# A change to a kernel

A Trainium2 kernel in Tile. Each change is traced through the code before it is run; then its result is given, and at the end why.

## The inputs

From the reference program:

~~~python
D_MODEL = 2048
BATCH = 1
SEQ = 256
DEPTH = 1
DEC_BATCH = 8
DEC_SEQ = 8
PAST_LEN = 1024
PAGE_SIZE = 128
D_CONV = D_MODEL // 2
CONV_WIDTH = 3
HEAD_DIM = 64
N_HEADS = (D_MODEL // 2) // HEAD_DIM
N_KV_HEADS = N_HEADS // 4
GROUP = N_HEADS // N_KV_HEADS
D_ATTN = N_HEADS * HEAD_DIM
D_KV = N_KV_HEADS * HEAD_DIM
WINDOW = 128
NUM_BUCKETS = 32
MAX_DISTANCE = 128
D_FF = -(-8 * D_MODEL // (3 * 256)) * 256
EPS = 1e-6
SPLIT_SIZES = (D_CONV, D_CONV, D_CONV, D_ATTN, D_KV, D_KV, D_MODEL, D_MODEL)
D_IN_PROJ = 3 * D_CONV + D_ATTN + 2 * D_KV + 2 * D_MODEL
kernel_name = 'hybrid_shortconv_swa_sink_decoder_step'
_drawn_inputs = setup_inputs
def setup_inputs(seed: int = 0) -> dict:
    key = jax.random.key(seed)
    ks = jax.random.split(key, 20)
    f32 = jnp.float32
    wc = min(WINDOW, PAST_LEN)
    def nrm(k, shape, scale):
        return jax.random.normal(k, shape, f32) * scale
    return {
        'x_prompt': nrm(ks[0], (BATCH, SEQ, D_MODEL), 1.0),
        'x_sample': nrm(ks[1], (DEC_BATCH, DEC_SEQ, D_MODEL), 1.0),
        'cache_k': nrm(ks[2], (DEPTH, DEC_BATCH, wc, N_KV_HEADS, HEAD_DIM), 1.0),
        'cache_v': nrm(ks[3], (DEPTH, DEC_BATCH, wc, N_KV_HEADS, HEAD_DIM), 1.0),
        'state_conv': nrm(ks[4], (DEPTH, DEC_BATCH, CONV_WIDTH - 1, D_CONV), 1.0),
        'rel_bias': nrm(ks[5], (NUM_BUCKETS, N_HEADS), 0.5),
        'w_in': nrm(ks[6], (DEPTH, D_MODEL, D_IN_PROJ), D_MODEL ** -0.5),
        'w_conv': nrm(ks[7], (DEPTH, CONV_WIDTH, D_CONV), CONV_WIDTH ** -0.5),
        'w_conv_out': nrm(ks[8], (DEPTH, D_CONV, D_MODEL), D_CONV ** -0.5),
        'sinks': nrm(ks[9], (DEPTH, N_HEADS), 0.5),
        'w_attn_out': nrm(ks[10], (DEPTH, D_ATTN, D_MODEL), D_ATTN ** -0.5),
        'w_o': nrm(ks[11], (DEPTH, D_MODEL, D_MODEL), D_MODEL ** -0.5),
        'g_mix': 1.0 + nrm(ks[12], (DEPTH, D_MODEL), 0.02),
        'g_ffn': 1.0 + nrm(ks[13], (DEPTH, D_MODEL), 0.02),
        'w_gate': nrm(ks[14], (DEPTH, D_MODEL, D_FF), D_MODEL ** -0.5),
        'w_up': nrm(ks[15], (DEPTH, D_MODEL, D_FF), D_MODEL ** -0.5),
        'w_down': nrm(ks[16], (DEPTH, D_FF, D_MODEL), D_FF ** -0.5),
        'g_final': 1.0 + nrm(ks[17], (D_MODEL,), 0.02),
    }
def setup_inputs(seed=0):
    import zlib
    import numpy as np
    out = dict(_drawn_inputs(seed))
    spreads = {}
    factors = {'sinks': 8.0, 'g_ffn': 4.149, 'g_final': 2.825}
    for name, (base, spread) in spreads.items():
        noise = np.random.default_rng([zlib.crc32(name.encode()), seed]).standard_normal(out[name].shape)
        drawn = base * np.exp(spread * noise) if base else spread * noise
        out[name] = __import__('jax').numpy.asarray(drawn.astype(out[name].dtype))
    for name, factor in factors.items():
        out[name] = (out[name] * factor).astype(out[name].dtype)
    return out
~~~

## The kernel

This version passes the check below. Parts that the changes do not touch are left out, as marked.

~~~python
import math
from contextlib import ExitStack
import concourse.bass as bass
import concourse.tile as tile
from concourse import mybir
from concourse._compat import with_exitstack
F32 = mybir.dt.float32
F32R = mybir.dt.float32r
AF = mybir.ActivationFunctionType
ALU = mybir.AluOpType
AX = mybir.AxisListType
PSUM = bass.MemoryType.PSUM
D = 2048
TP, NB, TS = 256, 8, 8
T = TP + NB * TS
DC = 1024
NH, NKV, HD, GRP = 16, 4, 64, 4
DKV = NKV * HD
WIN = 128
NBK = 32
FF = 5632
EPS = 1e-6
NEG = -1.0e30
P = 128
KC = D // P
CW = 256
KT = 4
O_B, O_C, O_H, O_Q = 0, DC, 2 * DC, 3 * DC
O_GC = O_Q + NH * HD
O_GA = O_GC + D
EL = 384
VX = 16 + KC * T
LAG = 3
VW = 16
E0 = D - 512
TR = T - P
NS = 5
JS = T // NS
NP = 8
JT = T // NP
JR = P // NP
JM = 2 * JT - JR
XB = [1] * 4 + [2] * 6
LEAD_X, LEAD_C, LEAD_A, LEAD_M, LEAD_F, LEAD_L = 16, 8, 8, 24, 40, 48
TOK = [(0, 128), (128, 128), (256, 64)]
@with_exitstack
def hybrid_layer(ctx: ExitStack, tc: tile.TileContext, a: dict, o: list):
    nc = tc.nc
    y_0, y_r, nk_p, nv_p, nk_s, nv_s, ncv = o
    w_in, w_kv, w_co, w_ao, w_o, w_g, w_u, w_d = (
        a[n] for n in ("w_in", "w_kv", "w_conv_out", "w_attn_out", "w_o", "w_gate", "w_up", "w_down")
    )
    cst = ctx.enter_context(tc.tile_pool(name="cst", bufs=1))
    wp = ctx.enter_context(tc.tile_pool(name="wp", bufs=3))
    wk = ctx.enter_context(tc.tile_pool(name="wk", bufs=2))
    acc = ctx.enter_context(tc.tile_pool(name="acc", bufs=4, space=PSUM))
    aux_p = ExitStack()
    aux = [aux_p.enter_context(tc.tile_pool(name="aux", bufs=4, space=PSUM))]
    dr = ctx.enter_context(tc.tile_pool(name="dr", bufs=1, space=bass.MemoryType.DRAM))
    def ps_acc(name):
        return acc.tile([P, 512], F32, tag="acc", name=name)
    def ps_aux(name):
        return aux[0].tile([P, 512], F32, tag="aux", name=name)
    uid = [0]
    def u(s):
        uid[0] += 1
        return f"{s}_{uid[0]}"
    def after(*marks):
        es = ExitStack()
        for m in marks:
            es.enter_context(tc.issue_after(m.ins))
        return es
    UL = TP + 2 + NB * (TS + 2)
    def tmp(tag, name):
        return wk.tile([P, UL], F32, tag=tag, name=u(name))
    def raw_tile():
        return wp.tile([P, KT, CW], F32, tag="wraw", name=u("wraw"), bufs=4)
    def placed(ap):
        return ap.rearrange("p (s j) -> p s j", s=NP)
    def turns(ap):
        return ap.rearrange("p s (i b) -> p i s b", b=4)
    def fives(ap):
        return ap.rearrange("p (s j) -> p s j", s=NS)
    def rows_in(flat, lead, step, at):
        def row(k):
            return fives(flat[:, lead:lead + NS * step])[:, :, at(k):at(k) + JS]
        return row
    def row_tiles(pool, names, n, lead, tags=None):
        step = n * JS + 16
        size = -(-(lead + NS * step) // JS) * JS
        tiles = [pool.tile([P, size], F32R, tag=t, name=n_) for n_, t in zip(names, tags or names)]
        return [rows_in(t, lead, step, lambda k: k * JS) for t in tiles]
    def part_tiles():
        hi = wp.tile([P, KT, CW], F32R, tag="whi", name=u("whi"), bufs=3)
        lo = wp.tile([P, KT, CW], F32R, tag="wlo", name=u("wlo"), bufs=3)
        return hi, lo
    def split_to(hi, lo, src):
        last["hi"] = nc.scalar.activation(hi, src, AF.Copy)
        last["lo"] = nc.vector.tensor_sub(lo, src, hi.bitcast(F32))
    def load_cols(w, k0, n, c0, behind=()):
        raw = raw_tile()
        mark["load"] = nc.sync.dma_start(raw[:, :n, :], w[c0 // CW, :, k0:k0 + n, :])
        hi, lo = part_tiles()
        with after(*behind):
            split_to(hi[:, :n, :], lo[:, :n, :], raw[:, :n, :])
        return hi, lo
# ... lines 107 to 109 left out
    last = {}
    def tick():
        if side_work[0] is not None:
            with after(*last.values()):
                next(side_work[0], None)
    def passes(order, end):
        seq, low = [], []
        for k, c in order:
            if end and low and low[-1][1] != c:
                seq, low = seq + low, []
            seq += [(k, c, 0), (k, c, 1)]
            low.append((k, c, 2))
            if len(low) > LAG:
                seq.append(low.pop(0))
        return seq + low
    def product(load, nk, xh, xl, name, tiles=None, loaded=None):
        ps = [ps_acc(u(name)) for _ in range(2)]
        k0 = 0
        for n in tiles or [min(KT, nk - k) for k in range(0, nk, KT)]:
            hi, lo = load(k0, n)
            if loaded:
                loaded()
            order = [(k, c) for k in range(n) for c in range(2)]
            if k0 + n == nk:
                order.sort(key=lambda kc: kc[1])
            for k, c, i in passes(order, k0 + n == nk):
                kc = k0 + k
                w, x = ((hi, xh), (hi, xl), (lo, xh))[i]
                last["mm"] = nc.tensor.matmul(
                    turns(fives(ps[c][:, :T])), w[:, k, c * P:(c + 1) * P], turns(x(kc)),
                    start=(kc == 0 and i == 0), stop=(kc == nk - 1 and i == 2),
                )
            k0 += n
            while pending:
                with after(last["lo"], last["mm"]):
                    pending.pop(0)()
            tick()
        return ps
    def two_parts(src, tags=("ta", "tb")):
        n = src.shape[-1]
        hi, lo = (wk.tile([P, UL], F32R, tag=t, name=u("part"))[:, :n] for t in tags)
        nc.scalar.activation(hi, src, AF.Copy)
        nc.vector.tensor_sub(lo, src, hi.bitcast(F32))
        return hi, lo
    def nudge(rows, weights, n):
        x, w = (bass.AP(r.tensor, r.offset, [list(r.ap[0]), [1, m]]) for r, m in ((rows(0), n), (weights(0), P)))
        nc.tensor.matmul(ps_aux(u("nudge"))[:, :n], w, x, start=True, stop=True)
    def over_partitions(out, parts):
        for i, x in enumerate(parts):
            nc.tensor.matmul(out, ones_r, x, start=i == 0, stop=i == 1)
    def flip(ap):
        *rest, (step, n) = ap.ap
        return bass.AP(ap.tensor, ap.offset + (n - 1) * step, [*rest, (-step, n)])
    ident = cst.tile([P, P], F32, name="ident")
    ones = cst.tile([P, 1], F32, name="ones")
    ones_r = cst.tile([P, P], F32R, name="ones_r")
    nc.vector.memset(ones, 1.0)
    nc.vector.tensor_copy(ones_r, ones.to_broadcast([P, P]))
    st_sb = cst.tile([P, 8, 2 * NB], F32, name="st_sb")
    sink_bc = cst.tile([P, NH], F32, name="sink_bc")
    nsink = cst.tile([P, NH], F32, name="nsink")
    sink_s = cst.tile([P, 1], F32, name="sink_s")
    bias_s = cst.tile([P, WIN + TS], F32, name="bias_s")
    blk = cst.tile([64, NB], F32, name="blk")
    rb = cst.tile([P, T], F32, name="rb")
    rbsq = cst.tile([P, T], F32, name="rbsq")
    rbq = cst.tile([P, T], F32, name="rbq")
    def rstd_of(ss, shape, name, pool, out=None):
        v = pool.tile(shape, F32, tag=f"rs_v{shape[1]}", name=u(name))
        nc.vector.tensor_scalar(v, ss, 1.0 / D, EPS, op0=ALU.mult, op1=ALU.add)
        return inv_root(v, shape, name, pool, out)
    def inv_root(v, shape, name, pool, out=None):
        s = pool.tile(shape, F32, tag=f"rs_s{shape[1]}", name=u(name))
        r = pool.tile(shape, F32, tag=f"rs_r{shape[1]}", name=u(name))
        last["root"] = nc.scalar.activation(s, v, AF.Sqrt)
        nc.vector.reciprocal(r, s)
        nc.vector.scalar_tensor_tensor(s, r, -0.5, r, op0=ALU.mult, op1=ALU.mult)
        nc.vector.tensor_mul(s, s, v)
        out = r if out is None else out
        last["inv"] = nc.vector.scalar_tensor_tensor(out, s, 1.5, r, op0=ALU.add, op1=ALU.mult)
        return out
    def sum_root(ss, shape, name, pool):
        v, s, r = (pool.tile(shape, F32, name=name + x) for x in "vsr")
        nc.scalar.activation(s, ss, AF.Sqrt, bias=eps, scale=1.0 / D)
        nc.scalar.activation(v, ss, AF.Identity, bias=eps, scale=1.0 / D)
        nc.vector.reciprocal(r, s)
        nc.vector.scalar_tensor_tensor(s, r, -0.5, r, op0=ALU.mult, op1=ALU.mult)
        nc.vector.tensor_mul(s, s, v)
        nc.vector.scalar_tensor_tensor(r, s, 1.5, r, op0=ALU.add, op1=ALU.mult)
        return r
    xp = ctx.enter_context(tc.tile_pool(name="xp", bufs=1))
    xh, xl = row_tiles(xp, ("xh_t", "xl_t"), KC, LEAD_X, ("xh", "xl"))
    xv = xp.tile([P, VX + 56], F32, name="xv")
    g_mix, g_ffn, wcv, g_fin = xv[:, 0:VW], xv[:, VX:VX + 16], xv[:, VX + 16:VX + 40], xv[:, VX + 40:]
    hT = xv[:, VW:VX].rearrange("p (k t) -> p k t", k=KC)
    e_scr = dr.tile([NH, EL], F32, name="e_scr")
    def in_pair(c0, name, **kw):
        return product(lambda k0, n: load_cols(w_in, k0, n, c0), KC, xh, xl, name, **kw)
    zp = ExitStack()
    zz = zp.enter_context(tc.tile_pool(name="zz", bufs=1, side="right"))
    qs = zz.tile([P, 2, NB, GRP * TS], F32, name="qs")
    kT = zz.tile([P, 2, T], F32, name="kT")
    vT = zz.tile([P, 2, T], F32, name="vT")
    vn = [zz.tile([P, DKV], F32, name=f"vn{t}") for t in range(3)]
    xacc = zz.tile([P, T], F32, name="xacc")
    rel = zz.tile([NBK, NH], F32, name="rel")
    oh = zz.tile([NBK, WIN], F32, name="oh")
    rel_r = zz.tile([NBK, 2, NH], F32R, name="rel_r")
    oh_r = zz.tile([NBK, WIN], F32R, name="oh_r")
    sp = ExitStack()
    st = sp.enter_context(tc.tile_pool(name="st", bufs=1))
    def x_load(i, eng=nc.sync):
        c0, c1 = (VW + sum(XB[:j]) * T if 0 < j < len(XB) else j and VX + 56 for j in (i, i + 1))
        return eng.dma_start(xv[:, c0:c1], a["x_v"][:, c0:c1])
    x_load(0)
    first_w = wp.tile([P, KT // 2, 2 * DKV], F32, tag="wraw", name="first_w", bufs=4)
    nc.scalar.dma_start(first_w[:, 0, 0:CW], w_kv[0, :, 0, 0:CW])
    nc.sync.dma_start(first_w[:, 0, CW:], w_kv[0, :, 0, CW:])
    behind = x_load(1, nc.scalar)
    first_root = st.tile([P, 1], F32, name="first_root")
# ... lines 230 to 233 left out
    )
    wm = ps_aux("wm")
    one = lambda n: nc.const_aps.tensor(1.0, [P, n], mybir.dt.bfloat16)
    for n in [CW] * 15 + [P] * 7:
        nc.tensor.matmul(wm[:, :n], one(P), one(n), start=True, stop=True)
    def x_prep(kc):
        if kc == 0:
            m1 = nc.vector.tensor_scalar(xh(kc), fives(hT[:, kc, :]), g_mix[:, kc:kc + 1], None, op0=ALU.mult)
        else:
            m1 = nc.scalar.activation(xh(kc), fives(hT[:, kc, :]), AF.Copy, scale=g_mix[:, kc:kc + 1])
        m2 = nc.vector.scalar_tensor_tensor(
            xl(kc), fives(hT[:, kc, :]), g_mix[:, kc:kc + 1], xh(kc).bitcast(F32),
            op0=ALU.mult, op1=ALU.subtract,
        )
        mark[kc] = (m1, m2)
    CK = 2 * DKV
    pairs = {0: first_w}
    def load_kv(k0, n):
        if k0 - k0 % 2 not in pairs:
            pairs[k0] = wp.tile([P, KT // 2, CK], F32, tag="wraw", name=u("wraw"), bufs=4)
        raw = pairs[k0 - k0 % 2][:, k0 % 2:]
# ... lines 255 to 259 left out
        hi = wp.tile([P, KT // 2, CK], F32R, tag="whi", name=u("whi"), bufs=3)
        lo = wp.tile([P, KT // 2, CK], F32R, tag="wlo", name=u("wlo"), bufs=3)
# ... lines 262 to 265 left out
                last["lo"] = nc.vector.tensor_sub(lo[:, 0, :], raw[:, 0, :], hi[:, 0, :].bitcast(F32))
# ... lines 267 to 272 left out
    def kv_product(tiles, x_after):
        ps = [ps_acc(u("kv")) for _ in range(4)]
        k0 = 0
        x_prep(0)
        for i, n in enumerate(tiles):
# ... lines 278 to 290 left out
            for k, c, m in seq:
# ... lines 292 to 296 left out
                w, x = ((hi, xh), (hi, xl), (lo, xh))[m]
                last["mm"] = nc.tensor.matmul(
                    turns(fives(ps[c][:, :T])), w[:, k, c * P:(c + 1) * P], turns(x(kc)),
                    start=(kc == 0 and m == 0), stop=(kc == KC - 1 and m == 2),
                )
            k0 += n
# ... lines 303 to 306 left out
    gate = st.tile([P, 1], F32, name="gate")
    def small_loads():
        behind = nc.gpsimd.tensor_copy(gate, xh(7)[:, 0, 0:1].bitcast(F32))
        with after(behind):
            nc.gpsimd.dma_start(rel, a["rel_bias"])
            nc.gpsimd.dma_start(oh, a["c_onehot"])
            nc.gpsimd.dma_start(sink_bc, sk[0].partition_broadcast(P))
            nc.gpsimd.dma_start(sink_s, bass.AP(sk.tensor, sk.offset, [[1, NH], [0, TS], [1, 1]]))
            nc.gpsimd.dma_start(st_sb, a["state_t"])
            nc.gpsimd.dma_start(blk, a["c_block"])
    def squares(*chunks):
        for k in chunks:
            t = tmp("t" + "abcd"[k % 4], "sq")[:, :T] if k else xacc
            nc.scalar.activation(t, hT[:, k, :], AF.Square)
            if k:
                nc.vector.tensor_add(xacc, xacc, t)
    def start_rest():
        yield
# ... lines 325 to 338 left out
    for _ in side_work[0]:
        pass
    for c in range(2):
        nc.scalar.activation(kT[:, c, :], ps_kv[c][:, :T], AF.Copy)
    for c in range(2):
        nc.scalar.activation(vT[:, c, :], ps_kv[2 + c][:, :T], AF.Copy)
    sp.close()
    class spare:
        @staticmethod
        def tile(shape, dtype, tag, name):
            return tmp({"v": "tb", "s": "tc", "r": "td"}[tag[3]], name)[:, :shape[1]]
    def first_norm():
        squares(12, 13, 14, 15)
        nc.vector.tensor_scalar(nsink, sink_bc, -1.0, None, op0=ALU.mult)
        e_sb = pr.tile([P, 2, 2 * WIN], F32, tag="w", name="e_sb", bufs=1).rearrange("p g k -> p (g k)")[:NH, :EL]
        nc.vector.memset(e_sb, NEG)
        parts = two_parts(xacc)
        nc.vector.tensor_copy(oh_r, oh)
        nc.scalar.activation(rel_r[:, 0], rel, AF.Copy)
        nc.vector.tensor_sub(rel_r[:, 1], rel, rel_r[:, 0].bitcast(F32))
        yield
        prb, pe_ = ps_aux("prb"), ps_aux("pe_")
        for i in range(2):
            nc.tensor.matmul(pe_[:NH, :WIN], rel_r[:, i], oh_r, start=i == 0, stop=i == 1)
        over_partitions(prb[:, :T], parts)
        rstd_of(prb[:, :T], [P, T], "r1", spare, out=rb)
        nc.vector.tensor_scalar(rbq, rb, HD ** -0.5, None, op0=ALU.mult)
        for z in (vT, kT):
            for c in range(2):
                nc.vector.tensor_mul(z[:, c, :], z[:, c, :], rb)
        nc.vector.tensor_mul(rbsq, rb, rb)
        nc.vector.tensor_copy(e_sb[:, WIN - 1:2 * WIN - 1], pe_[:NH, :WIN])
        nc.gpsimd.dma_start(e_scr, e_sb)
        nc.gpsimd.dma_start(
            bias_s, bass.AP(e_scr.tensor, e_scr.offset + WIN - TS, [[EL, NH], [1, TS], [1, WIN + TS]])
        )
        for _ in range(3):
            yield
    yp = ExitStack()
    yy = yp.enter_context(tc.tile_pool(name="yy", bufs=1))
    cv_h, cv_l = row_tiles(yy, ("cv_h", "cv_l"), 8, LEAD_C)
    at_row = 2 * NS * JS + JS
    at_t = yy.tile([P, LEAD_A + 8 * at_row + 16], F32R, name="at_t")
    def at_rows(part):
        return [rows_in(at_t, LEAD_A + ch * at_row, 2 * JS + 16, lambda _: part * JS)(0) for ch in range(8)]
    at_h, at_l = (rows.__getitem__ for rows in (at_rows(0), at_rows(1)))
    g18 = yy.tile([P, 8, 2 + 2 * NB], F32, name="g18")
    pr_p = ExitStack()
    pr = pr_p.enter_context(tc.tile_pool(name="pr", bufs=1, side="right"))
    k2 = pr.tile([P, NKV, 2, TP], F32R, name="k2")
    k2h, k2l = k2[:, :, 0], k2[:, :, 1]
    sides = pr.tile([P, 2, WIN], F32, name="sides")
# ... lines 391 to 396 left out
    def q2(ch, par):
        o = LEAD_A + ch * at_row + par * TP
        return at_t[:, o:o + TP]
    def kv_natural(t):
# ... lines 401 to 408 left out
        if t > 0:
            kn = pr.tile([P, 4, WIN], F32, tag="s", name=u("kn"), bufs=3).rearrange("p g k -> p (g k)")[:, :DKV]
# ... lines 411 to 419 left out
    def cache_shift():
        for b in range(0, NB, 2):
            for dst, src in ((nk_s, a["cache_k"]), (nv_s, a["cache_v"])):
                with after(mark["load"]):
                    nc.sync.dma_start(
                        dst[0, b:b + 2, 0:WIN - TS].rearrange("b t h d -> t b (h d)"),
                        src[0, b:b + 2, TS:WIN].rearrange("b t h d -> t b (h d)"),
                    )
                yield
    def bias_load(kv, gp):
        bias = pr.tile([P, 2, 2 * WIN], F32, tag="bias", name=u("bias"), bufs=2)
        nc.gpsimd.dma_start(
            bias,
            bass.AP(
                e_scr.tensor, e_scr.offset + (kv * GRP + gp * 2) * EL, [[1, P], [EL, 2], [1, 2 * WIN]]
            ),
        )
        return bias
    def prompt_scores(kv, gp, bias):
        j, par = kv // 2, kv % 2
        s = pr.tile([P, 4, WIN], F32, tag="s", name=u("s"), bufs=3)
# ... lines 441 to 451 left out
        w = pr.tile([P, 2, 2 * WIN], F32, tag="w", name=u("w"), bufs=1)
# ... lines 453 to 458 left out
    def prompt_softmax(kv, gp, s):
        h0 = kv * GRP + gp * 2
        mx = wk.tile([P, 2, 2], F32, tag="mx", name=u("mx"))
        den = wk.tile([P, 2, 2], F32, tag="den", name=u("den"))
        es = wk.tile([P, 2, 2], F32, tag="es", name=u("es"))
# ... lines 464 to 476 left out
    def prompt_norm(s, den, es):
        nc.vector.tensor_add(den, den, es)
        nc.vector.reciprocal(den, den)
        for n in range(4):
            nc.vector.tensor_scalar(s[:, n], s[:, n], den[:, n // 2, n % 2:n % 2 + 1], None, op0=ALU.mult)
    def prompt_pt(s):
        pt = pr.tile([P, 3, 2 * WIN], F32, tag="pT", name=u("pT"), bufs=4)
# ... lines 484 to 494 left out
    def prompt_pv(j, gp, pts):
# ... lines 496 to 504 left out
        for g in range(2):
            src = po.rearrange("p (b g s j) -> p g b s j", b=2, g=2, j=JS)[:, g]
            ch = j * 4 + gp * 2 + g
            two_to(*(x(ch)[:, 0:TP // JS, :].rearrange("p (b s) j -> p b s j", b=2) for x in (at_h, at_l)), src)
    def two_to(dh, dl, src):
        nc.scalar.activation(dh, src, AF.Copy)
        nc.vector.tensor_sub(dl, src, dh.bitcast(F32))
# ... lines 512 to 534 left out
    def sample_attention(sm):
        kf = sm.tile([P, NB, 2, W2], F32, name="kf")
        for h in range(0, NB, 2):
            nc.gpsimd.dma_start(kf[:, h:h + 2, :, 0:WIN], a["cache_kt"][:, h:h + 2])
        s = sm.tile([P, NB, W2], F32, name="s_s")
# ... lines 540 to 563 left out
        def vals(b):
            cv = sm.tile([P, DKV], F32, tag="ckv", name=u("cv"), bufs=8)
            nc.gpsimd.dma_start(cv, a["cache_v"][0, b].rearrange("t h d -> t (h d)"))
            return cv
        cvs = {b: vals(b) for b in range(NB)}
        mx = wk.tile([P, NB], F32, tag="smx", name="smx")
        den = wk.tile([P, NB], F32, tag="sden", name="sden")
        es = wk.tile([P, NB], F32, tag="ses", name="ses")
# ... lines 572 to 585 left out
        pn = sm.tile([P, NB, TS], F32, name="pnew")
        nc.vector.tensor_copy(pn, s[:, :, WIN:W2])
        yield
        ptw = sm.tile([P, NB * P], F32, name="ptw")
# ... lines 590 to 596 left out
        pns = sm.tile([64, P], F32, name="pns")
        nc.vector.tensor_copy(pns, pp[:64, 0:P])
        ptn = sm.tile([64, NB, P], F32, name="ptn")
# ... lines 600 to 631 left out
    def keys_twice():
        for kv in range(NKV):
            j, r0 = kv // 2, kv % 2 * 64
            src = kT[r0:r0 + 64, j, 0:TP]
            for o0 in (r0, 64 - r0):
                nc.scalar.activation(k2h[o0:o0 + 64, kv, :], src, AF.Copy)
            for o0 in (r0, 64 - r0):
                nc.vector.tensor_sub(k2l[o0:o0 + 64, kv, :], src, k2h[r0:r0 + 64, kv, :].bitcast(F32))
            yield
    def kv_work():
        yield from first_norm()
        for t in range(3):
            kv_natural(t)
            yield
        yield from keys_twice()
    def attention():
        yield from prompt_attention()
        pr_p.close()
        with tc.tile_pool(name="sm", bufs=1, side="right") as sm:
            yield from sample_attention(sm)
# ... lines 652 to 675 left out
        ps = in_pair(O_C + cp * CW, "C")
# ... lines 677 to 680 left out
        ps = in_pair(O_H + cp * CW, "H")
# ... lines 682 to 707 left out
        ps = in_pair(O_B + cp * CW, "B")
# ... lines 709 to 723 left out
    mm = mp_.enter_context(tc.tile_pool(name="mm", bufs=1, side="right"))
    m_h, m_l = row_tiles(mm, ("m_h", "m_l"), KC, LEAD_M)
    def conv_state():
        nc.gpsimd.dma_start(ncv, g18)
        yield
        yield from cache_shift()
    side_work[0] = conv_state()
    for mp in range(8):
        c0 = mp * CW
# ... lines 733 to 740 left out
        ps = product(
            lambda k0, n: load_cols(w_co, k0, n, c0), 8,
            cv_h, cv_l, "yc",
        )
        for c in range(2):
            nc.vector.tensor_mul(sg["gc", c], ps[c][:, :T], sg["gc", c])
        ps = product(
            lambda k0, n: load_cols(w_ao, k0, n, c0), 8, at_h, at_l, "ya",
        )
# ... lines 750 to 755 left out
    hp = ctx.enter_context(tc.tile_pool(name="hp", bufs=1))
    hacc = hp.tile([P, T], F32, name="hacc")
    rb2 = hp.tile([P, T], F32, name="rb2")
    hh, hl = row_tiles(xp, ("hh_t", "hl_t"), KC, LEAD_X, ("xh", "xl"))
    for mp in range(8):
        c0 = mp * CW
        ps = product(
            lambda k0, n: load_cols(w_o, k0, n, c0), KC,
            m_h, m_l, "wo",
        )
# ... lines 766 to 781 left out
    aux[0] = ctx.enter_context(tc.tile_pool(name="aux2", bufs=3, space=PSUM))
    row_p = ctx.enter_context(tc.tile_pool(name="row_p", bufs=1, space=PSUM))
    rowacc = row_p.tile([P, 512], F32, name="rowacc")
    fp = ctx.enter_context(tc.tile_pool(name="fp", bufs=1))
    op = ctx.enter_context(tc.tile_pool(name="op", bufs=1))
    FH = (28, 16)
    A_ALL = NP * (FH[0] * JM + 32) + LEAD_L + FH[0] * P
    ylow = op.tile([P, E0], F32, name="ylow")
    def a_rows(half):
        nf = FH[half]
        per = nf // 2
        step = per * JM + 16
        flat = fp.tile([P, LEAD_F + A_ALL], F32R, tag="at", name=u("a_t"))[:, LEAD_F:]
        ends = [2 * NP * step + LEAD_L + i * nf * P for i in range(3)]
        def move(k):
            g = k // per * NP * step
            return placed(flat[:, g:g + NP * step])[:, :, k % per * JM:(k % per + 1) * JM]
        low, first = (lambda k, e=e: flat[:, e + k * P:e + (k + 1) * P] for e in ends[:2])
        return move, low, first, flat[:, ends[2]:] if half else None
    def parts_of(row):
        return placed(row[:, 0:P]), placed(row[:, P:])
    def h_parts(k):
        return parts_of(hT[:, k, :])
    def down(half, c0):
        nf, f0 = FH[half], half * FH[0]
        ps = [ps_acc(u("dn")) for _ in range(4)]
        low = ps_aux(u("dl")) if c0 < E0 else rowacc
        sets = [[k] for k in range(0, nf, 2)]
        sets[-2:] = [sets[-2] + sets[-1]]
        for i, k0s in enumerate(sets):
            parts = {}
            for k0 in k0s:
                raw = wp.tile([P, 2, 512], F32, tag="wraw", name=u("wraw"), bufs=4)
                nc.sync.dma_start(raw, w_d[c0 // 512, :, f0 + k0:f0 + k0 + 2, :])
                hi = wp.tile([P, 2, 512], F32R, tag="whi", name=u("whi"), bufs=3)
                lo = wp.tile([P, 2, 512], F32R, tag="wlo", name=u("wlo"), bufs=3)
                split_to(hi, lo, raw)
                for j in range(2):
                    parts[k0 + j] = (hi[:, j, :], lo[:, j, :])
            end = i == len(sets) - 1
            order = [(k, c) for k in parts for c in range(4)]
            if end or i == 0:
                order.sort(key=lambda kc: kc[1])
            for k, c, m in passes(order, end):
                cs = slice(c * P, (c + 1) * P)
                if m == 0:
                    nc.tensor.matmul(
                        turns(placed(ps[c])), parts[k][0][:, cs], turns(a_move(k)), start=k == 0, stop=False
                    )
                elif m == 1 and c == 0:
                    nc.tensor.matmul(
                        low, a_low(k), parts[k][0], start=k == 0, stop=k == nf - 1 and c0 < E0
                    )
                elif m == 2:
                    last["mm"] = nc.tensor.matmul(
                        turns(placed(ps[c])[:, :, 0:JT]), parts[k][1][:, cs], turns(a_move(k)[:, :, 0:JT]),
                        start=False, stop=k == nf - 1,
                    )
            if pending and i % 2 == 1:
                with after(last["lo"], last["mm"]):
                    pending.pop(0)()
        mark["out"] = []
        for c in range(4):
            k = c0 // P + c
            got, (first, rest) = placed(ps[c]), h_parts(k)
            nc.vector.tensor_add(first, first, got[:, :, 0:JR])
            nc.vector.tensor_add(rest, rest, got[:, :, JR:JT])
            mark["out"].append(nc.vector.tensor_add(rest, rest, got[:, :, JT:]))
        if c0 < E0:
            ys = ylow[:, c0:c0 + 512]
            if half == 0:
                nc.scalar.activation(ys, low, AF.Copy)
            else:
                nc.vector.tensor_add(ys, low, ys)
    for half in range(2):
        f0 = 0 if half == 0 else FH[0]
        nf = FH[half]
        a_move, a_low, a_first, free = a_rows(half)
        for fpair in range(nf // 2):
            c0 = (f0 + fpair * 2) * P
            if half == 0 and fpair == 1:
                nudge(hh, hl, P)
            psg = product(
                lambda k0, n: load_cols(w_g, k0, n, c0), KC,
                hh, hl, "fg",
            )
            if half == 0 and fpair == 0:
                pss = ps_aux("pss2")
                over_partitions(pss[:, :T], two_parts(hacc, ("tc", "td")))
                rstd_of(pss[:, :T], [P, T], "r2", hp, out=rb2)
            gs = []
            for c in range(2):
                t, t2 = tmp("ta", "gs")[:, :T], tmp("tb", "sg")[:, :T]
                nc.vector.tensor_mul(t, psg[c][:, :T], rb2)
                last["sig"] = nc.scalar.activation(t2, t, AF.Sigmoid)
                nc.vector.tensor_mul(t, t, t2)
                nc.vector.tensor_mul(t, t, rb2)
                gs.append(t)
            if half == 1 and fpair == 0:
                nudge(hh, hl, P)
            psu = product(
                lambda k0, n: load_cols(w_u, k0, n, c0), KC,
                hh, hl, "fu",
            )
            for c in range(2):
                nc.vector.tensor_mul(gs[c], psu[c][:, :T], gs[c])
                f = fpair * 2 + c
                (first, rest), row = parts_of(gs[c]), a_move(f)
                nc.scalar.activation(row[:, :, JR:JT], rest, AF.Copy)
                last["hi"] = nc.scalar.activation(row[:, :, 0:JR], first, AF.Copy)
                nc.vector.tensor_sub(row[:, :, JT:], rest, row[:, :, JR:JT].bitcast(F32))
                last["lo"] = nc.vector.tensor_sub(placed(a_low(f)), first, row[:, :, 0:JR].bitcast(F32))
                if half == 1:
                    nc.scalar.activation(a_first(f), gs[c][:, 0:P], AF.Copy)
        if half == 1:
            ya = xp.tile([P, 2, D], F32, tag="xh", name="ya")
            y0, gfb = ya[:, 0, :], ya[:, 1, :]
            nc.gpsimd.dma_start(gfb, a["g_final"].partition_broadcast(P))
            ssf = op.tile([P, 4], F32, name="ssf")
            yacc = op.tile([P, TR], F32, name="yacc")
            def row_squares(i, src):
                jk = op.tile([P, 512], F32, tag="jk", name=u("jk"))
                nc.scalar.activation(
                    jk[:, :src.shape[-1]], src, AF.Square, scale=D ** -0.5, accum_out=ssf[:, i:i + 1]
                )
            def rows_of(c0):
                pt = ps_aux(u("fa"))
                for c in range(4):
                    nc.tensor.transpose(pt[:, c * P:(c + 1) * P], hT[:, c0 // P + c, 0:P], ident)
                y = y0[:, c0:c0 + 512]
                nc.vector.tensor_add(y, pt, ylow[:, c0:c0 + 512])
                row_squares(c0 // 512, y)
                nc.vector.tensor_mul(y, y, gfb[:, c0:c0 + 512])
            def rest_square(k):
                sq = tmp("td", "sq")[:, :TR] if k else yacc
                nc.scalar.activation(sq, hT[:, k, P:T], AF.Square)
                return sq
            def rest_factor(k):
                rest = hT[:, k, P:T]
                last["hi"] = nc.scalar.activation(rest, rest, AF.Copy, scale=g_fin[:, k:k + 1])
            def rest_of(chunks):
                for k in chunks:
                    sq = rest_square(k)
                    if k:
                        nc.vector.tensor_add(yacc, yacc, sq)
                    rest_factor(k)
            warm = op.tile([P, 1], F32, name="warm")
            eps = op.tile([P, 1], F32, name="eps")
            nc.vector.memset(eps, EPS)
            with after(last["sig"]):
                nc.scalar.activation(warm, ones, AF.Sqrt)
        for c0 in range(0, D if half == 0 else E0, 512):
            down(half, c0)
            if half == 1:
                pending.append(lambda c0=c0: rows_of(c0))
                pending.append(lambda c0=c0: rest_of(range(c0 // P, c0 // P + 4)))
    nf = FH[1]
    es = slice(E0, D)
    held = []
    more = xp.tile([P, 5 * KT * CW], F32R, tag="xl", name="more")
    blocks = [t[:, i * KT * CW:(i + 1) * KT * CW].rearrange("p (k n) -> p k n", k=2) for t in (free, more) for i in range(5)]
    for j in range(nf // 2):
        raw = wp.tile([P, 2, 512], F32, tag="wraw", name=u("wraw"), bufs=4)
        nc.sync.dma_start(raw, w_d[E0 // 512, :, FH[0] + 2 * j:FH[0] + 2 * j + 2, :])
        if j < 5:
            hi, lo = blocks[2 * j:2 * j + 2]
        else:
            hi = wp.tile([P, 2, 512], F32R, tag="whi", name=u("whi"), bufs=3)
            lo = wp.tile([P, 2, 512], F32R, tag="wlo", name=u("wlo"), bufs=3)
        with after(*(mark["out"][j:j + 1] if j == 2 else mark["out"][3:] if j > 2 else ())):
            split_to(hi, lo, raw)
        held += [(hi[:, i, :], lo[:, i, :]) for i in range(2)]
    ps = [ps_acc(u("dn")) for _ in range(4)]
    sets = [(k, k + 1) for k in range(0, nf, 2)]
    sets[-2:] = [sets[-2] + sets[-1]]
    for i, ks in enumerate(sets):
        end = i == len(sets) - 1
        order = [(k, c) for k in ks for c in range(4)]
# ... lines 960 to 969 left out
                last["mm"] = nc.tensor.matmul(
                    turns(placed(ps[c])[:, :, 0:JT]), held[k][1][:, cs], turns(a_move(k)[:, :, 0:JT]),
                    start=False, stop=k == nf - 1, skip_group_check=True,
                )
# ... lines 974 to 976 left out
    s3, h3, v, s, r = (op.tile([P, 1], F32, name=n) for n in ("s3", "h3", "vf", "sf", "rr"))
# ... lines 978 to 981 left out
    for c in range(4):
# ... lines 983 to 987 left out
        sqs.append(rest_square(k))
        with after(last["out"]):
            if c:
                nc.vector.tensor_add(yacc, yacc, sqs[c - 1])
            if c < 2:
                last["out"] = nc.vector.tensor_add(first, first, got[:, :, 0:JR])
    nc.vector.tensor_add(yacc, yacc, sqs[3])
    for c in (2, 3):
        k = E0 // P + c
        first, _ = h_parts(k)
        nc.vector.tensor_add(first, first, placed(ps[c])[:, :, 0:JR])
    for c in range(4):
        rest_factor(E0 // P + c)
    for k in range(nf):
        (wh, wl), xhk, xlk = held[k], a_first(k), a_low(k)
        for m, x in enumerate((xhk, xlk)):
            last["mm"] = nc.tensor.matmul(rowacc, x, wh, start=False, stop=k == nf - 1 and m == 1)
        if k == 3:
            with after(last["mm"]):
                pn = ps_aux("pn")
                nc.tensor.matmul(pn[:, :TR], ones_r.bitcast(F32), yacc, start=True, stop=True)
                for c in range(4):
                    last["mm"] = nc.tensor.matmul(
                        rowacc[:, c * P:(c + 1) * P], hT[:, E0 // P + c, 0:P], ident, start=False, stop=False,
                        is_transpose=True,
                    )
# ... lines 1014 to 1016 left out
    for k0, k1 in ((0, 3), (3, 5), (5, 8), (8, 10), (10, 13), (13, 15), (15, KC)):
        yq = yqs[k0 // 5][:, k0 % 5:k0 % 5 + k1 - k0]
        with after(*ahead):
            ahead = (nc.vector.tensor_mul(yq, hT[:, k0:k1, P:T], rf.unsqueeze(1).to_broadcast([P, k1 - k0, TR])),)
        nc.sync.dma_start(y_r[:, k0:k1, :], yq)
    row_squares(3, rowacc)
    part = ssf[:, 3:4]
    nc.scalar.activation(s, part, AF.Sqrt, bias=s3)
# ... lines 1025 to 1038 left out
    nc.vector.scalar_tensor_tensor(y0[:, es], rowacc, r, gfb[:, es], op0=ALU.mult, op1=ALU.mult)
    send(E0, D)
_INS = ['x_v', 'cache_k', 'cache_kt', 'cache_v', 'state_t', 'rel_bias', 'w_in', 'w_kv',
        'w_conv_out', 'sinks', 'w_attn_out', 'w_o', 'w_gate', 'w_up', 'w_down', 'g_final']
_OUTS = [(P, D), (P, KC, T - P), (1, 1, WIN, NKV, HD), (1, 1, WIN, NKV, HD),
         (1, NB, WIN, NKV, HD), (1, NB, WIN, NKV, HD), (P, 8, 2 + 2 * NB)]
def _bucket(dist):
    half = NBK // 2
    if dist < half:
        return dist
    return min(half + int(math.log(dist / half) / math.log(WIN / half) * (NBK - half)), NBK - 1)
def kernel(**inputs):
    import numpy as _np
    import concourse.bacc as _bacc
    import concourse.tile as _tile
    from concourse import mybir as _mybir
    from concourse.bass_utils import run_bass_kernel_spmd as _run
    onehot = _np.zeros((NBK, WIN), _np.float32)
    for c in range(WIN):
        onehot[_bucket(c), c] = 1.0
    block = _np.zeros((64, NB), _np.float32)
    for r in range(64):
        block[r, r // TS] = 1.0
    def by_feature(rows):
        return _np.asarray(rows).T.reshape(-1, P, rows.shape[0]).transpose(1, 0, 2)
    x = _np.concatenate([_np.asarray(inputs[n]).reshape(-1, D) for n in ("x_prompt", "x_sample")])
    vec = _np.concatenate([_np.asarray(inputs[n]).reshape(-1, P) for n in ("g_mix", "g_ffn", "w_conv", "g_final")])
    inputs["x_v"] = _np.concatenate([vec.T[:, :16], by_feature(x).reshape(P, -1), vec.T[:, 16:]], axis=1)
    inputs["state_t"] = by_feature(_np.asarray(inputs["state_conv"]).reshape(2 * NB, DC))
    inputs["cache_kt"] = _np.asarray(inputs["cache_k"]).reshape(NB, WIN, 2, P).transpose(3, 0, 2, 1)
    def by_block(w, n=CW):
        return w.reshape(-1, P, w.shape[1] // n, n).transpose(2, 1, 0, 3)
    w = _np.asarray(inputs["w_in"])[0]
    heads = _np.arange(NH * HD).reshape(2, 2, 4, HD).transpose(0, 2, 1, 3).reshape(-1)
    o_q, o_k, o_gc = 3 * DC, 3 * DC + NH * HD, 3 * DC + NH * HD + 2 * DKV
    inputs["w_in"] = by_block(_np.concatenate([w[:, :o_q], w[:, o_q + heads], w[:, o_gc:]], axis=1))
    inputs["w_kv"] = by_block(w[:, o_k:o_gc], 2 * DKV)
    inputs["w_attn_out"] = by_block(_np.asarray(inputs["w_attn_out"])[0][heads])
    for n in ("w_conv_out", "w_o", "w_gate", "w_up"):
        inputs[n] = by_block(_np.asarray(inputs[n])[0])
    inputs["w_down"] = by_block(_np.asarray(inputs["w_down"])[0], 512)
    nc = _bacc.Bacc("TRN2", target_bir_lowering=False, num_devices=1)
    arrays, args, outs = {}, {}, []
    for name, v in [(n, inputs[n]) for n in _INS] + [("c_onehot", onehot), ("c_block", block)]:
        v = _np.ascontiguousarray(v)
        arrays[f"in_{name}_dram"] = v
        args[name] = nc.dram_tensor(f"in_{name}_dram", v.shape, _mybir.dt.from_np(v.dtype), kind="ExternalInput").ap()
    for i, shape in enumerate(_OUTS):
        outs.append(nc.dram_tensor(f"out_{i}_dram", shape, F32, kind="ExternalOutput").ap())
    with _tile.TileContext(nc) as tc:
        hybrid_layer(tc, args, outs)
    r = _run(nc, [arrays], core_ids=[0])
    res = [r.results[0][f"out_{i}_dram"] for i in range(len(_OUTS))]
    ncv = _np.asarray(res.pop()).transpose(2, 1, 0)
    rest = _np.asarray(res[1]).transpose(2, 1, 0).reshape(T - P, D)
    res[:2] = _np.concatenate([res[0], rest[:TP - P]])[None], rest[TP - P:].reshape(NB, TS, D)
    res.insert(4, ncv[:2].reshape(1, 1, 2, DC))
    return (*res, ncv[2:].reshape(1, NB, 2, DC))
~~~

## The check

Each version is built for the chip and then run in the instruction-level simulator with its race detector on. The run must end, and the outputs must be finite and agree with the reference within bounds. A version can fail by a data race, a semaphore race, a deadlock, NaN or inf, wrong values, a read of memory that it has not written, or a refusal by the build. The simulator fills memory that was never written with NaN and refuses most reads of bytes that still belong to an earlier tile. Tile gives a tile its slot at its first write; tiles of one tag take their slots in the order in which the code first writes them, while other ready work may be reordered; a deadlock over slots is found when the kernel is built. The race detector takes semaphore waits and drains, with what follows from them, as order. Queue order serves between TensorE's matmuls and transposes, except in the row-tile case below; on another engine it does not order a compute instruction's write after an earlier compute instruction's read, whatever the distance. It also counts as data races, when nothing orders them, two engines on one PSUM bank and 32-partition quadrant, reads included; two matmuls from different row tiles of one tiling mode into one bank and quadrant; and two Pool instructions in which different Q7 cores both read or both write the same 16 partitions, the cores being counted from each operand's start partition. A wait on an engine's compute instruction covers its earlier compute instructions. Most reads of SBUF or PSUM bytes last written under another tensor's name are refused, padding included.

## Change 1, to the kernel above

~~~diff
--- before.py
+++ after.py
@@ -145,18 +145,16 @@
                     pending.pop(0)()
             tick()
         return ps
-    def two_parts(src, tags=("ta", "tb")):
-        n = src.shape[-1]
-        hi, lo = (wk.tile([P, UL], F32R, tag=t, name=u("part"))[:, :n] for t in tags)
-        nc.scalar.activation(hi, src, AF.Copy)
-        nc.vector.tensor_sub(lo, src, hi.bitcast(F32))
+    def two_rows(src, hi, lo):
+        nc.scalar.activation(hi, fives(src), AF.Copy)
+        nc.vector.tensor_sub(lo, fives(src), hi.bitcast(F32))
         return hi, lo
     def nudge(rows, weights, n):
         x, w = (bass.AP(r.tensor, r.offset, [list(r.ap[0]), [1, m]]) for r, m in ((rows(0), n), (weights(0), P)))
         nc.tensor.matmul(ps_aux(u("nudge"))[:, :n], w, x, start=True, stop=True)
     def over_partitions(out, parts):
         for i, x in enumerate(parts):
-            nc.tensor.matmul(out, ones_r, x, start=i == 0, stop=i == 1)
+            nc.tensor.matmul(turns(fives(out)), ones_r, turns(x), start=i == 0, stop=i == 1)
     def flip(ap):
         *rest, (step, n) = ap.ap
         return bass.AP(ap.tensor, ap.offset + (n - 1) * step, [*rest, (-step, n)])
@@ -212,10 +210,7 @@
     vT = zz.tile([P, 2, T], F32, name="vT")
     vn = [zz.tile([P, DKV], F32, name=f"vn{t}") for t in range(3)]
     xacc = zz.tile([P, T], F32, name="xacc")
-    rel = zz.tile([NBK, NH], F32, name="rel")
-    oh = zz.tile([NBK, WIN], F32, name="oh")
-    rel_r = zz.tile([NBK, 2, NH], F32R, name="rel_r")
-    oh_r = zz.tile([NBK, WIN], F32R, name="oh_r")
+    relT = zz.tile([NH, NBK], F32, name="relT")
     sp = ExitStack()
     st = sp.enter_context(tc.tile_pool(name="st", bufs=1))
     def x_load(i, eng=nc.sync):
@@ -308,8 +303,7 @@
     def small_loads():
         behind = nc.gpsimd.tensor_copy(gate, xh(7)[:, 0, 0:1].bitcast(F32))
         with after(behind):
-            nc.gpsimd.dma_start(rel, a["rel_bias"])
-            nc.gpsimd.dma_start(oh, a["c_onehot"])
+            nc.gpsimd.dma_start(relT, a["rel_bias"].rearrange("b h -> h b"))
             nc.gpsimd.dma_start(sink_bc, sk[0].partition_broadcast(P))
             nc.gpsimd.dma_start(sink_s, bass.AP(sk.tensor, sk.offset, [[1, NH], [0, TS], [1, 1]]))
             nc.gpsimd.dma_start(st_sb, a["state_t"])
@@ -352,14 +346,14 @@
         nc.vector.tensor_scalar(nsink, sink_bc, -1.0, None, op0=ALU.mult)
         e_sb = pr.tile([P, 2, 2 * WIN], F32, tag="w", name="e_sb", bufs=1).rearrange("p g k -> p (g k)")[:NH, :EL]
         nc.vector.memset(e_sb, NEG)
-        parts = two_parts(xacc)
-        nc.vector.tensor_copy(oh_r, oh)
-        nc.scalar.activation(rel_r[:, 0], rel, AF.Copy)
-        nc.vector.tensor_sub(rel_r[:, 1], rel, rel_r[:, 0].bitcast(F32))
-        yield
-        prb, pe_ = ps_aux("prb"), ps_aux("pe_")
-        for i in range(2):
-            nc.tensor.matmul(pe_[:NH, :WIN], rel_r[:, i], oh_r, start=i == 0, stop=i == 1)
+        parts = two_rows(xacc, at_h(7), at_l(7))
+        at, one_each = [_bucket(c) for c in range(WIN)], NBK // 2
+        nc.gpsimd.tensor_copy(e_sb[:, WIN - 1:WIN - 1 + one_each], relT[:, :one_each])
+        for b in range(one_each, NBK):
+            c, n = WIN - 1 + at.index(b), at.count(b)
+            nc.gpsimd.tensor_copy(e_sb[:, c:c + n], relT[:, b:b + 1].to_broadcast([NH, n]))
+        yield
+        prb = ps_aux("prb")
         over_partitions(prb[:, :T], parts)
         rstd_of(prb[:, :T], [P, T], "r1", spare, out=rb)
         nc.vector.tensor_scalar(rbq, rb, HD ** -0.5, None, op0=ALU.mult)
@@ -367,7 +361,6 @@
             for c in range(2):
                 nc.vector.tensor_mul(z[:, c, :], z[:, c, :], rb)
         nc.vector.tensor_mul(rbsq, rb, rb)
-        nc.vector.tensor_copy(e_sb[:, WIN - 1:2 * WIN - 1], pe_[:NH, :WIN])
         nc.gpsimd.dma_start(e_scr, e_sb)
         nc.gpsimd.dma_start(
             bias_s, bass.AP(e_scr.tensor, e_scr.offset + WIN - TS, [[EL, NH], [1, TS], [1, WIN + TS]])
@@ -798,28 +791,59 @@
             return placed(flat[:, g:g + NP * step])[:, :, k % per * JM:(k % per + 1) * JM]
         low, first = (lambda k, e=e: flat[:, e + k * P:e + (k + 1) * P] for e in ends[:2])
         return move, low, first, flat[:, ends[2]:] if half else None
+    def a_fives():
+        step = FH[0] * JS + 16
+        part = -(-NS * step // JS) * JS
+        flat = fp.tile([P, LEAD_F + A_ALL], F32R, tag="at", name=u("a_t"))
+        return [rows_in(flat, LEAD_C + i * part, step, lambda k: k * JS) for i in range(2)]
     def parts_of(row):
         return placed(row[:, 0:P]), placed(row[:, P:])
     def h_parts(k):
         return parts_of(hT[:, k, :])
-    def down(half, c0):
-        nf, f0 = FH[half], half * FH[0]
+    def down_weights(half, c0, k0):
+        raw = wp.tile([P, 2, 512], F32, tag="wraw", name=u("wraw"), bufs=4)
+        k = half * FH[0] + k0
+        nc.sync.dma_start(raw, w_d[c0 // 512, :, k:k + 2, :])
+        hi = wp.tile([P, 2, 512], F32R, tag="whi", name=u("whi"), bufs=3)
+        lo = wp.tile([P, 2, 512], F32R, tag="wlo", name=u("wlo"), bufs=3)
+        split_to(hi, lo, raw)
+        return {k0 + j: (hi[:, j, :], lo[:, j, :]) for j in range(2)}
+    def sets_of(nf):
+        sets = [(k, k + 1) for k in range(0, nf, 2)]
+        sets[-2:] = [sets[-2] + sets[-1]]
+        return sets
+    def down_first(c0):
+        nf = FH[0]
+        ps = [ps_acc(u("dn")) for _ in range(4)]
+        sets = sets_of(nf)
+        for i, ks in enumerate(sets):
+            parts = {}
+            for k in ks[::2]:
+                parts |= down_weights(0, c0, k)
+            end = i == len(sets) - 1
+            order = [(k, c) for k in ks for c in range(4)]
+            if end or i == 0:
+                order.sort(key=lambda kc: kc[1])
+            for k, c, m in passes(order, end):
+                w, x = ((0, a_hi), (0, a_lo), (1, a_hi))[m]
+                last["mm"] = nc.tensor.matmul(
+                    turns(fives(ps[c][:, :T])), parts[k][w][:, c * P:(c + 1) * P], turns(x(k)),
+                    start=k == 0 and m == 0, stop=k == nf - 1 and m == 2,
+                )
+        for c in range(4):
+            k = c0 // P + c
+            nc.vector.tensor_add(hT[:, k, :], ps[c][:, :T], hT[:, k, :])
+    def down(c0):
+        nf = FH[1]
         ps = [ps_acc(u("dn")) for _ in range(4)]
         low = ps_aux(u("dl")) if c0 < E0 else rowacc
-        sets = [[k] for k in range(0, nf, 2)]
-        sets[-2:] = [sets[-2] + sets[-1]]
-        for i, k0s in enumerate(sets):
+        sets = sets_of(nf)
+        for i, ks in enumerate(sets):
             parts = {}
-            for k0 in k0s:
-                raw = wp.tile([P, 2, 512], F32, tag="wraw", name=u("wraw"), bufs=4)
-                nc.sync.dma_start(raw, w_d[c0 // 512, :, f0 + k0:f0 + k0 + 2, :])
-                hi = wp.tile([P, 2, 512], F32R, tag="whi", name=u("whi"), bufs=3)
-                lo = wp.tile([P, 2, 512], F32R, tag="wlo", name=u("wlo"), bufs=3)
-                split_to(hi, lo, raw)
-                for j in range(2):
-                    parts[k0 + j] = (hi[:, j, :], lo[:, j, :])
+            for k in ks[::2]:
+                parts |= down_weights(1, c0, k)
             end = i == len(sets) - 1
-            order = [(k, c) for k in parts for c in range(4)]
+            order = [(k, c) for k in ks for c in range(4)]
             if end or i == 0:
                 order.sort(key=lambda kc: kc[1])
             for k, c, m in passes(order, end):
@@ -848,26 +872,23 @@
             nc.vector.tensor_add(rest, rest, got[:, :, JR:JT])
             mark["out"].append(nc.vector.tensor_add(rest, rest, got[:, :, JT:]))
         if c0 < E0:
-            ys = ylow[:, c0:c0 + 512]
-            if half == 0:
-                nc.scalar.activation(ys, low, AF.Copy)
-            else:
-                nc.vector.tensor_add(ys, low, ys)
+            nc.scalar.activation(ylow[:, c0:c0 + 512], low, AF.Copy)
     for half in range(2):
         f0 = 0 if half == 0 else FH[0]
         nf = FH[half]
-        a_move, a_low, a_first, free = a_rows(half)
+        if half == 0:
+            a_hi, a_lo = a_fives()
+        else:
+            a_move, a_low, a_first, free = a_rows(half)
         for fpair in range(nf // 2):
             c0 = (f0 + fpair * 2) * P
-            if half == 0 and fpair == 1:
-                nudge(hh, hl, P)
             psg = product(
                 lambda k0, n: load_cols(w_g, k0, n, c0), KC,
                 hh, hl, "fg",
             )
             if half == 0 and fpair == 0:
                 pss = ps_aux("pss2")
-                over_partitions(pss[:, :T], two_parts(hacc, ("tc", "td")))
+                over_partitions(pss[:, :T], two_rows(hacc, a_hi(FH[0] - 1), a_lo(FH[0] - 1)))
                 rstd_of(pss[:, :T], [P, T], "r2", hp, out=rb2)
             gs = []
             for c in range(2):
@@ -877,8 +898,6 @@
                 nc.vector.tensor_mul(t, t, t2)
                 nc.vector.tensor_mul(t, t, rb2)
                 gs.append(t)
-            if half == 1 and fpair == 0:
-                nudge(hh, hl, P)
             psu = product(
                 lambda k0, n: load_cols(w_u, k0, n, c0), KC,
                 hh, hl, "fu",
@@ -886,13 +905,15 @@
             for c in range(2):
                 nc.vector.tensor_mul(gs[c], psu[c][:, :T], gs[c])
                 f = fpair * 2 + c
+                if half == 0:
+                    split_to(a_hi(f), a_lo(f), fives(gs[c]))
+                    continue
                 (first, rest), row = parts_of(gs[c]), a_move(f)
                 nc.scalar.activation(row[:, :, JR:JT], rest, AF.Copy)
                 last["hi"] = nc.scalar.activation(row[:, :, 0:JR], first, AF.Copy)
                 nc.vector.tensor_sub(row[:, :, JT:], rest, row[:, :, JR:JT].bitcast(F32))
                 last["lo"] = nc.vector.tensor_sub(placed(a_low(f)), first, row[:, :, 0:JR].bitcast(F32))
-                if half == 1:
-                    nc.scalar.activation(a_first(f), gs[c][:, 0:P], AF.Copy)
+                nc.scalar.activation(a_first(f), gs[c][:, 0:P], AF.Copy)
         if half == 1:
             ya = xp.tile([P, 2, D], F32, tag="xh", name="ya")
             y0, gfb = ya[:, 0, :], ya[:, 1, :]
@@ -931,8 +952,10 @@
             with after(last["sig"]):
                 nc.scalar.activation(warm, ones, AF.Sqrt)
         for c0 in range(0, D if half == 0 else E0, 512):
-            down(half, c0)
-            if half == 1:
+            if half == 0:
+                down_first(c0)
+            else:
+                down(c0)
                 pending.append(lambda c0=c0: rows_of(c0))
                 pending.append(lambda c0=c0: rest_of(range(c0 // P, c0 // P + 4)))
     nf = FH[1]
@@ -1053,9 +1076,6 @@
     import concourse.tile as _tile
     from concourse import mybir as _mybir
     from concourse.bass_utils import run_bass_kernel_spmd as _run
-    onehot = _np.zeros((NBK, WIN), _np.float32)
-    for c in range(WIN):
-        onehot[_bucket(c), c] = 1.0
     block = _np.zeros((64, NB), _np.float32)
     for r in range(64):
         block[r, r // TS] = 1.0
@@ -1079,7 +1099,7 @@
     inputs["w_down"] = by_block(_np.asarray(inputs["w_down"])[0], 512)
     nc = _bacc.Bacc("TRN2", target_bir_lowering=False, num_devices=1)
     arrays, args, outs = {}, {}, []
-    for name, v in [(n, inputs[n]) for n in _INS] + [("c_onehot", onehot), ("c_block", block)]:
+    for name, v in [(n, inputs[n]) for n in _INS] + [("c_block", block)]:
         v = _np.ascontiguousarray(v)
         arrays[f"in_{name}_dram"] = v
         args[name] = nc.dram_tensor(f"in_{name}_dram", v.shape, _mybir.dt.from_np(v.dtype), kind="ExternalInput").ap()
~~~

### Trace

1. Inventory, in diff order.
- `two_parts` (wk tags ta/tb) becomes `two_rows`, splitting into caller rows; `over_partitions` takes turned patterns.
- `rel`, `oh`, `rel_r`, `oh_r` become `relT` [16, 32], with a transposed load.
- `first_norm`: parts go to `at_h(7)`, `at_l(7)`; the table comes from Pool copies; the `pe_` bank goes.
- `a_fives` lays tag "at" out as two halves for half 0.
- `down_weights`, `sets_of`, `down_first` are new; `down` serves half 1 only.
- `ylow` is a plain copy; both `nudge` calls go.
- hacc parts use row 27 of the new layout; half 0 stores through `split_to`.
- The `c_onehot` input goes.

2. Bucket copies. Distances 0..15 map to themselves, so one copy fills columns 127..142. For d=16, 17, 18 the scaled log is 0, 0.47, 0.91, giving bucket 16 with three columns from 143. d=19 gives 1.32 (17), d=46 gives 8.13 (24), d=127 gives 15.94 (31), ending at column 254. Are there gaps? The mapping is monotone and each of 16..31 occurs, so `at.index(b)` always finds one. Head h on partition h reads `relT[h, b]`, which equals the old one-hot product.

3. Pool operands. Every copy is SBUF to SBUF, fp32, start partition 0, 16 partitions, so Q7 core 0 alone. Column ranges are disjoint, no copy reads another's output, and the memset and the loads are ordered by Tile's semaphores. The DMA of `relT` has a source step of 16 elements, so the Trainium skill's DMA rules give one descriptor per element: 512, slow but legal. Destination [16, 32] matches "h b".

4. Scratch in `at_t`. at_row = 2*5*64+64 = 704. Row 7 starts at 8+4928 = 4936, and 5*144 = 720 ends it at 5656, the exact tile size. hi takes 0..63 and lo 64..127 of each 144. Could `q_out` overwrite row 7 before the sum reads it? `rbq`, the query scale, is produced only after the sum's matmuls in `first_norm`, and any overlap within one tile is tracked. `q_out`'s body is partly left out; the printed producer order is enough.

5. `over_partitions`. Output 320 columns as 5 x 64, turned to [16, 5, 4]; x has the same shape. Two matmuls, start then stop, one bank. Column order agrees on both sides.

6. `a_fives`. step = 28*64+16 = 1808; 5*1808 = 9040, rounded up to 142*64 = 9088. The second half ends at 8+9088+9040 = 18136. The tile has 40+14592+48+3584 = 18264 columns, so it fits. Row 27 occupies 1728..1791 of each 1808. The hacc parts there are read by the "pss2" matmuls during fpair 0, and rewritten only in fpair 13, as a tracked write after read on one tile.

7. `down_first`. nf=28 gives 14 pairs, 13 sets, the last (24,25,26,27). First set, sorted by c: (0,c,0) starts each of four separate banks. A middle set, (12,13), has no start. Last set: on each change of c the held low passes flush, so (27,c,2) is last for its bank and carries stop. Products are hi·hi, hi·lo, lo·hi. Two weight pairs are live in the last set against bufs=3. The result is added to all 320 columns of `hT`, in natural order. Half 0 is therefore complete in `hT`, including the first 128 tokens.

8. `ylow`. Each c0 < 1536 is written once, by half 1, before `rows_of` reads it. The half-0 part it used to carry is now in `hT`. That closes.

9. `rowacc`. Which matmul opened this bank before? In `down(0, 1536)`, `low = ps_aux(u("dl")) if c0 < E0 else rowacc`, with `start=k == 0, stop=k == nf - 1 and c0 < E0`. So half 0 at c0=E0 issued start=True at k=0 into `rowacc` and left the group open for the tail. Now `down_first(c0)` at c0=1536 names no `rowacc`. `down` runs over `range(0, E0, 512)` in half 1: 0, 512, 1024. The branch `else rowacc` is never taken.

10. Who opens `rowacc` now? The printed tail uses `matmul(rowacc, x, wh, start=False, ...)` for k=0..15, and four transposes with `start=False`. Could a left-out tail line open it? Those lines are untouched. Had one of them cleared the bits there, the earlier version would have lost its half-0 low term at the next write, which it needs; so a start in them is not compatible with the version that passed. No memset of `rowacc` appears in any printed line either.

11. What does the first tail matmul meet? `row_p` takes its bank after `aux_p`'s pool gives way to "aux2" with 3 buffers: acc holds 4 of the 8 banks, so `rowacc` sits on one of the four former aux banks. Those banks took the transposes, scores and sums. By the Trainium skill's PSUM page, a matmul without `first_mm` adds where the bit is set and overwrites where it is clear, and the bits survive a change of tenant. Columns written by the last aux group have their bits set. So k=0, m=0 adds onto an earlier aux tile's data, which means reading bytes under another tensor's name. If the simulator let that through, stale sums would land in columns 1536..2047 of the first 128 rows.

12. Is the group check relevant? `skip_group_check=True` stands on the printed `ps` matmul of the tail but on no printed `rowacc` matmul. How that check reports an unopened group is not shown, so a refusal of that kind stays possible.

13. Removed nudges. Each wrote a throwaway aux bank and read rows that product matmuls read anyway; their waits protected no other access visible here. Half 1's `a_rows` tile in tag "at" takes the slot only once `down_first`'s matmuls are finished.

14. Ranking. Tables, scratch rows, the new layout and the half-0 product all trace correctly. The missing start on `rowacc` holds on every schedule. It should surface at the first tail matmul there, as accumulation over an earlier tile's bytes; plain wrong values are the second reading, a group complaint the third.

Verdict before the run: it reads memory that it has not written, or goes out of bounds (chance of passing: 4 in 100).

### Result

The version read memory that it had not written, or went out of bounds.

~~~text
RuntimeError: Attempt to read data for psum tensor rowacc_7520 (id: 160) accessed memory that's potentially conflicting with
  - spo_361_2750 (line 63, id: 72)
~~~

## Trying a fix

Steps 9 to 11 found it: nothing printed opens `rowacc` any more. The message's `rowacc_7520` (id 160) is the accumulating tile; `spo_361_2750` (line 63, id 72) is the former aux tile whose bytes it adds to. The first tail product must start the group.

~~~diff
--- before.py
+++ after.py
@@ -1025,5 +1025,7 @@
         (wh, wl), xhk, xlk = held[k], a_first(k), a_low(k)
         for m, x in enumerate((xhk, xlk)):
-            last["mm"] = nc.tensor.matmul(rowacc, x, wh, start=False, stop=k == nf - 1 and m == 1)
+            last["mm"] = nc.tensor.matmul(
+                rowacc, x, wh, start=k == 0 and m == 0, stop=k == nf - 1 and m == 1,
+            )
         if k == 3:
             with after(last["mm"]):
~~~

The product at k=0, m=0 writes all 512 columns and 128 partitions, so it overwrites the old bytes; the other 31 products and the four transposes after k=3 add to it. Half 0 already reaches these rows through `hT`. Space is unchanged. The remaining risks are an earlier write to `rowacc` in a left-out line, which the start would discard, and a race or value error that the refusal hid. Both look small. Chance of passing: 88 in 100.

The patched version passed the check.

The pass confirms that one start at k=0, m=0 cures the fault, with no order added and no part of the change given up; the patched version was not run on a chip. The forecast's fear of an earlier `rowacc` write in a left-out line, which the start would discard, showed no effect. In `down(c0)` the `else rowacc` branch is never taken and the three `c0 < E0` tests are always true, so they could be cleared away.

## Why change 1 failed

The deciding rule is on the Trainium skill's PSUM page: without `first_mm` a matmul adds where the bit is set, so a group that lacks it inherits old data there; where the bit is clear it overwrites. Before the change, half 0's `start=k == 0` at `c0 = 1536` protected the tail. The refusal over ownership is the checker's. A chip would be harmed too: wherever the old bits are set, it would add an earlier aux tile's stale data into features 1536..2047 of the first 128 tokens, with no error (not run).

The trace in hindsight. Steps 9 to 11 decided it, and they hold. The recount agrees: 5656 columns for `at_t`, 18136 of 18264 for `a_fives`, 13 sets in `down_first`, columns 143 to 254 for the upper buckets. The message names the former tenant that step 11 inferred, and step 12's group complaint did not appear in either run. Step 10 reasoned around left-out tail lines, and the pass agrees with it. Step 4 leaned on `q_out`, which no printed line shows, so its order against row 7 rests on the passing run. The table, scratch rows and half-0 layout stand in the patched version.

To carry over. When a change splits or reroutes a function that also opened a long-lived PSUM accumulation, list every matmul into that bank and find which one now carries `start=True` first; a remaining branch that names the bank may no longer be reached.
